# A change to a kernel

A Trainium2 kernel in Tile. Each change is traced through the code before it is run; then its result is given, and at the end why.

## The inputs

From the reference program:

~~~python
D_MODEL = 2048
BATCH = 1
SEQ = 512
DEPTH = 1
CHUNK = 64
Q_BLOCK = 128
D_MIX = D_MODEL
HGRN_WIDTH = D_MIX // 2
HGRN_DK = 128
HGRN_HEADS = HGRN_WIDTH // HGRN_DK
HGRN_DV = HGRN_WIDTH // HGRN_HEADS
FOX_WIDTH = D_MIX - HGRN_WIDTH
FOX_HEAD_DIM = 128
FOX_HEADS = FOX_WIDTH // FOX_HEAD_DIM
D_FF = ((8 * D_MODEL // 3 + 255) // 256) * 256
CONV_WIDTH = 3
EPS = 1e-6
FOX_GATE_BIAS_OFFSET = 2.0
IN_SIZES = (HGRN_HEADS * HGRN_DK, HGRN_HEADS * HGRN_DK, HGRN_WIDTH, HGRN_WIDTH,
            FOX_WIDTH, FOX_WIDTH, FOX_WIDTH, FOX_HEADS)
D_IN = sum(IN_SIZES)
kernel_name = "hymba_hgrn2_fox_convffn_block"
_drawn_inputs = setup_inputs
def setup_inputs(seed: int = 0) -> dict:
    key = jax.random.key(seed)
    ks = jax.random.split(key, 16)
    nrm = lambda k, shape, s: jax.random.normal(k, shape, jnp.float32) * s
    return {
        'x': nrm(ks[0], (BATCH, SEQ, D_MODEL), 1.0),
        'norm1_gain': 1.0 + nrm(ks[1], (DEPTH, D_MODEL), 0.02),
        'w_in': nrm(ks[2], (DEPTH, D_MODEL, D_IN), D_MODEL ** -0.5),
        'hgrn_lb_param': nrm(ks[3], (DEPTH + 1, HGRN_HEADS * HGRN_DK), 0.5),
        'hgrn_norm_gain': 1.0 + nrm(ks[4], (DEPTH, HGRN_DV), 0.02),
        'fox_gate_bias': FOX_GATE_BIAS_OFFSET + nrm(ks[5], (DEPTH, FOX_HEADS), 0.1),
        'w_out': nrm(ks[6], (DEPTH, D_MIX, D_MODEL), D_MIX ** -0.5),
        'norm2_gain': 1.0 + nrm(ks[7], (DEPTH, D_MODEL), 0.02),
        'w_ffn_gate': nrm(ks[8], (DEPTH, D_MODEL, D_FF), D_MODEL ** -0.5),
        'w_ffn_up': nrm(ks[9], (DEPTH, D_MODEL, D_FF), D_MODEL ** -0.5),
        'ffn_conv_w': nrm(ks[10], (DEPTH, CONV_WIDTH, D_FF), CONV_WIDTH ** -0.5),
        'ffn_conv_b': nrm(ks[11], (DEPTH, D_FF), 0.02),
        'w_ffn_down': nrm(ks[12], (DEPTH, D_FF, D_MODEL), D_FF ** -0.5),
        'final_norm_gain': 1.0 + nrm(ks[13], (D_MODEL,), 0.02),
    }
def setup_inputs(seed=0):
    import zlib
    import numpy as np
    out = dict(_drawn_inputs(seed))
    spreads = {}
    factors = {'norm1_gain': 2.73,
     'hgrn_norm_gain': 6.597,
     'fox_gate_bias': 3.868,
     'norm2_gain': 4.107,
     'ffn_conv_b': 6.111,
     'final_norm_gain': 2.776}
    for name, (base, spread) in spreads.items():
        noise = np.random.default_rng([zlib.crc32(name.encode()), seed]).standard_normal(out[name].shape)
        drawn = base * np.exp(spread * noise) if base else spread * noise
        out[name] = __import__('jax').numpy.asarray(drawn.astype(out[name].dtype))
    for name, factor in factors.items():
        out[name] = (out[name] * factor).astype(out[name].dtype)
    return out
~~~

## The kernel

This version passes the check below. Parts that the changes do not touch are left out, as marked.

~~~python
from contextlib import ExitStack
import concourse.bass as bass
import concourse.tile as tile
from concourse import mybir
from concourse._compat import with_exitstack
from concourse.masks import make_identity
F32 = mybir.dt.float32
F32R = mybir.dt.float32r
I32 = mybir.dt.int32
AF = mybir.ActivationFunctionType
ALU = mybir.AluOpType
AX = mybir.AxisListType
P = 128
T = 512
D = 2048
KT = D // P
NH = 8
FF = 5632
NF = FF // P
GF = 11
NG = NF // GF
EPS = 1e-6
SCALE = 128.0**-0.5
NEG = -1.0e30
RAW = 1024
PIECE = 512
NLATE = 4
ND = KT - NLATE
WOPEN = 4
FBW = 40
AHEAD = 2
WARM = 10
NPIECE_A = 72 * KT * P // PIECE
NPIECE_D = NF * KT * P // PIECE
QH = T // 2
KP = KT // 2
FORM = KP * P
LEAD = 2
DMA_SUMS = False
C_G1, C_G2, C_G3 = 0, 16, 32
C_LB = 48
C_HG = 64
C_CW = 65
C_CB = C_CW + 3 * NF
C_FB = C_CB + NF
N_C = C_FB + 1
@with_exitstack
def tile_hymba_block(ctx: ExitStack, tc: tile.TileContext, xT, wst, wgu, wdn, wfb, consts, out, out_t):
    nc = tc.nc
    v, s, pe, gp = nc.vector, nc.scalar, nc.tensor, nc.gpsimd
    pools = {}
    def opened(name, bufs, side="left", **kw):
        cm = tc.tile_pool(name=name, bufs=bufs, side=side, reuse_waits="tile", **kw)
        pools[name] = (cm, cm.__enter__())
        return pools[name][1]
    def closed(*names):
        for name in names:
            pools.pop(name)[0].__exit__(None, None, None)
    cp = opened("cp", 1)
    sm = opened("sm", 2)
    mm = opened("mm", 4, space=bass.MemoryType.PSUM)
    mx = opened("mx", 4, space=bass.MemoryType.PSUM)
    pa = opened("pa", 32)
    wr = opened("wr", 2)
    wp = opened("wp", 4)
    cm = opened("cm", 1, "right")
    po = opened("po", 34, "right")
    px = opened("px", 16, "right")
    def A(dt=F32):
        return pa.tile([P, T], dt, name="at", tag="a")
    def O(dt=F32, shape=(P, T)):
        return po.tile(list(shape), dt, name="ot", tag="o")
    def X():
        return px.tile([P, T], F32, name="xt", tag="x")
    def MM():
        return mm.tile([P, T], F32, name="mmt", tag="mm")
    def MX():
        return mx.tile([P, T], F32, name="mxt", tag="mx")
    def f32(ap):
        return ap.bitcast(F32)
    con = cp.tile([P, N_C], F32, name="con")
    s.dma_start(out=con, in_=consts)
    ones = cp.tile([P, P], F32, name="ones")
    gp.memset(ones, 1.0)
    lead = sm.tile([P, 1], F32, name="lead")
    s.activation(lead, ones[:, 0:1], AF.Copy)
    warm = MX()
    for _ in range(WARM):
        pe.matmul(warm[:, 0:P], lhsT=ones, rhs=ones, start=True, stop=True)
    ident = cp.tile([P, P], F32, name="ident")
    make_identity(nc, ident)
    onesd = cm.tile([P, P], F32R, name="onesd")
    gp.memset(f32(onesd), 1.0 / P)
    epst = cp.tile([P, 1], F32, name="epst")
    gp.memset(epst, EPS)
    causal = cm.tile([P, P], F32, name="causal")
    gp.memset(causal, 1.0)
    gp.affine_select(out=causal, in_=causal, compare_op=ALU.is_ge, fill=0.0, base=0,
                     pattern=[[1, P]], channel_multiplier=-1)
    cmask = cm.tile([P, P], F32, name="cmask")
    gp.memset(cmask, 0.0)
    gp.affine_select(out=cmask, in_=cmask, compare_op=ALU.is_ge, fill=NEG, base=0,
                     pattern=[[-1, P]], channel_multiplier=1)
    class Stream:
        def __init__(self, src, npiece, wr, wp):
            self.src, self.npiece, self.wr, self.wp = src, npiece, wr, wp
            self.n = 0
            self.made = 0
            self.parts = {}
            self.pool = None
        def make(self):
# ... lines 112 to 114 left out
            if roff == 0:
                self.raw = self.wr.tile([P, RAW], F32, name="raw", tag="raw")
# ... lines 117 to 119 left out
            if self.pool is None:
                hi = self.wp.tile([P, PIECE], F32R, name="whi", tag="whi")
                lo = self.wp.tile([P, PIECE], F32R, name="wlo", tag="wlo")
# ... lines 123 to 128 left out
        def piece(self, ahead):
            piece, off = divmod(self.n * P, PIECE)
            while self.made <= min(piece + ahead, self.npiece - 1):
                self.make()
            self.parts = {p: x for p, x in self.parts.items() if p >= piece}
            return *self.parts[piece], off
        def block(self, ahead=AHEAD):
            hi, lo, off = self.piece(ahead)
            self.n += 1
            return hi[:, off:off + P], lo[:, off:off + P]
        def four(self, ahead=AHEAD):
            hi, lo, _ = self.piece(ahead)
            self.n += 4
            return hi, lo
    ws = Stream(wst, NPIECE_A, wr, wp)
    side = []
    def run(e):
        while e[1] <= 0:
            n = next(e[0], None)
            if n is None:
                side.remove(e)
                break
            e[1] = n
    def start(gen):
        side.append([gen, 0])
        run(side[-1])
    def step():
        for e in list(side):
            e[1] -= 1
            run(e)
    def finish():
        while side:
            step()
    def mms(ps, blocks, hs, first=True, last=True, ts=slice(0, T)):
        n = len(blocks)
        for i, (k, a, b) in enumerate(blocks):
            xh, xl = hs[k]
            pe.matmul(ps, lhsT=a, rhs=xh[:, ts], start=(first and i == 0), stop=False)
            pe.matmul(ps, lhsT=a, rhs=xl[:, ts], start=False, stop=False)
            pe.matmul(ps, lhsT=b, rhs=xh[:, ts], start=False, stop=(last and i == n - 1))
    def unit(ps, ks, hs, first=True, last=True):
        for i, k in enumerate(ks):
            mms(ps, [(k, *ws.block())], hs, first and i == 0, last and i == len(ks) - 1)
            step()
    def split(src, new, scale=None):
        hi, lo = new(F32R), new(F32R)
        if scale is None:
            s.activation(hi, src, AF.Copy)
            v.tensor_tensor(lo, src, f32(hi), op=ALU.subtract)
        else:
            s.activation(hi, src, AF.Copy, scale=scale)
            v.scalar_tensor_tensor(lo, src, scale, f32(hi), op0=ALU.mult, op1=ALU.subtract)
        return hi, lo
    def square_acc(acc, src, first, eng=v):
        if first:
            s.activation(acc, src, AF.Square)
        else:
            sq = sm.tile([P, T], F32, name="sq", tag="sq")
            sq = sq[:, 0:src.shape[1]]
            s.activation(sq, src, AF.Square)
            eng.tensor_tensor(acc, acc, sq, op=ALU.add)
    def rms_stats(accs, put, gap=0):
        n = accs[0].shape[1]
        m = n // P
        if gap:
            yield gap
        st = MX()
        for i in range(m):
            for j, acc in enumerate(accs):
                pe.matmul(st[:, i:i + 1], lhsT=acc[:, i * P:(i + 1) * P], rhs=ones[:, 0:1],
                          start=(j == 0), stop=(j == len(accs) - 1))
        va = sm.tile([P, 4], F32, name="va")[:, 0:m]
        v.tensor_scalar(va, st[:, 0:m], 1.0 / D, EPS, op0=ALU.mult, op1=ALU.add)
        sd = sm.tile([P, 4], F32, name="sd")[:, 0:m]
        s.activation(sd, va, AF.Sqrt)
        r0 = sm.tile([P, 4], F32, name="r0")[:, 0:m]
        v.reciprocal(r0, sd)
        u = sm.tile([P, 4], F32, name="u")[:, 0:m]
        for i in range(m):
            r = r0[:, i:i + 1]
            v.tensor_scalar(u[:, i:i + 1], r, r, va[:, i:i + 1], op0=ALU.mult, op1=ALU.mult)
        v.tensor_scalar(u, u, -0.5, 1.5, op0=ALU.mult, op1=ALU.add)
        dg = sm.tile([P, T], F32, name="dg", tag="sq")[:, 0:n]
        for i in range(m):
            v.tensor_scalar(dg[:, i * P:(i + 1) * P], ident, u[:, i:i + 1], r0[:, i:i + 1],
                            op0=ALU.mult, op1=ALU.mult)
        if gap:
            yield gap
        bc = MX()
        pe.matmul(bc[:, 0:n], lhsT=ones, rhs=dg, start=True, stop=True)
        put(u, r0, bc[:, 0:n])
    hs = []
    acc1 = O()
    def load_x(k):
        xk = X()
        nc.sync.dma_start(out=xk, in_=xT[k * P:(k + 1) * P, :])
        hs.append(split(xk, A, con[:, C_G1 + k:C_G1 + k + 1]))
        return xk
    def v_unit(first=False):
        pss = [MM() for _ in range(4)]
        for k in range(KT):
# ... lines 230 to 242 left out
    def v_out(pss):
        vt = []
        for i in range(4):
            t = X()
            if i % 2 == 0:
                s.activation(t, pss[i], AF.Copy, scale=rt1[:, i:i + 1])
            else:
                v.tensor_scalar_mul(t, pss[i], rt1[:, i:i + 1])
            vt.append(t)
        return vt
    def v_out_split(pss):
        vt = []
        for i in range(3):
            hi = px.tile([P, T], F32R, name="xt", tag="x")
            s.activation(hi, pss[i], AF.Copy, scale=rt1[:, i:i + 1])
            lo = px.tile([P, T], F32R, name="xt", tag="x")
            v.scalar_tensor_tensor(lo, pss[i], rt1[:, i:i + 1], f32(hi), op0=ALU.mult, op1=ALU.subtract)
            vt.append((hi, lo))
        t = X()
        v.tensor_scalar_mul(t, pss[3], rt1[:, 3:4])
        vt.append(t)
        return vt
    rt1 = cp.tile([P, 4], F32, name="rt1")
    R = cp.tile([P, T], F32, name="R", tag="R")
    def put1(u, r0, bc):
        v.tensor_tensor(rt1, u, r0, op=ALU.mult)
        s.activation(R, bc, AF.Copy)
    def before(k):
        for j in range(max(2 * k - 1, 0), min(2 * k + 1, KT)):
            xs.append(load_x(j))
        if k == 12:
            start(rms_stats([acc1], put1, 7))
    def after(k):
        for j in range(max(2 * k - 8, 0), min(2 * k - 6, KT)):
            square_acc(acc1, xs[j], j == 0, gp)
# ... lines 278 to 280 left out
    lmx = cp.tile([P, NH], F32, name="lmx")
    v.tensor_tensor(lmx, lbp[:, 0, :], lbp[:, 1, :], op=ALU.max)
    le = cp.tile([P, 2, NH], F32, name="le")
# ... lines 284 to 288 left out
    lb = cp.tile([P, NH], F32, name="lb")
    v.tensor_tensor(lb, le[:, 0, :], lmx, op=ALU.mult)
    lc = cp.tile([P, NH], F32, name="lc")
    v.tensor_tensor(lc, le[:, 1, :], lmx, op=ALU.mult)
    nlc = cp.tile([P, NH], F32, name="nlc")
# ... lines 294 to 297 left out
    for nm in ("qm", "qi", "km", "ke"):
        scl[nm] = [cm.tile([P, 4, 2], F32, name=f"s{nm}{b}") for b in range(2)]
# ... lines 300 to 302 left out
    def until(st, name):
        while name not in st:
            yield 1
    def project(st, name):
        ps = MM()
        unit(ps, range(KT), hs)
        st[name] = ps
    def hgrn_mix(h, vt, st):
# ... lines 311 to 336 left out
        v.tensor_tensor(z, z, ei, op=ALU.mult)
        def scaled(src, sc):
            t = O()
            v.tensor_tensor(t.rearrange("p (c b t) -> p c b t", b=2, t=64),
                            src.rearrange("p (c b t) -> p c b t", b=2, t=64),
                            sc.unsqueeze(3).broadcast_to([P, 4, 2, 64]), op=ALU.mult)
            return t
# ... lines 344 to 351 left out
        at = O()
# ... lines 353 to 375 left out
        S = O()
# ... lines 377 to 389 left out
        parts = split(osq, O)
        yield 6
        pms = MX()
        for i, part in enumerate(parts):
# ... lines 394 to 403 left out
    def hgrn_gate(st):
        yield from until(st, "g")
        g = O()
        v.tensor_tensor(g, st["g"], R, op=ALU.mult)
        sg = O()
        s.activation(sg, g, AF.Sigmoid)
        v.tensor_tensor(g, g, sg, op=ALU.mult)
        st["gate"] = g
    def hgrn(h, vt):
        st = {}
        start(hgrn_gate(st))
        start(hgrn_mix(h, vt, st))
        for name in "zqg":
            project(st, name)
    sel = cm.tile([FBW, NH], F32R, name="sel")
    cq = cm.tile([P, 4, NH], F32, name="cq")
    wfs, c2 = [], []
    def gate_weights():
        gp.memset(f32(sel), 0.0)
        s.activation(sel[0:NH], ident[0:NH, 0:NH], AF.Copy)
        s.activation(sel[32:FBW], ident[32:FBW, 32:FBW], AF.Copy)
        for i in range(2):
            raw = sm.tile([P, 8, NH], F32, name="wf")
            gp.dma_start(out=raw, in_=wfb[:, 8 * i:8 * i + 8])
            wf = O(F32R, (P, 8, FBW))
            gp.memset(f32(wf), 0.0)
            s.activation(wf[:, :, 0:NH], raw, AF.Copy)
            v.tensor_tensor(wf[:, :, 32:FBW], raw, f32(wf[:, :, 0:NH]), op=ALU.subtract)
            wfs.append(wf)
    def O8():
        return O(F32, (NH, T))
# ... lines 435 to 456 left out
        s2 = O8()
        v.tensor_tensor(s2, ex, ex, op=ALU.mult)
# ... lines 459 to 483 left out
    def gates():
        pf = MM()
        for k in range(KT):
            for i in range(2):
                pe.matmul(pf[0:FBW], lhsT=wfs[k // 8][:, k % 8], rhs=hs[k][i],
                          start=(k == 0 and i == 0), stop=(k == KT - 1 and i == 1))
        start(gates_mix(pf))
# ... lines 491 to 498 left out
    def fox_mix(h, vt, st):
# ... lines 500 to 515 left out
        last = sm.tile([P, P], F32, name="last")
        def scores(i):
# ... lines 518 to 527 left out
            nm = sm.tile([P, 1], F32, name="nm")
            v.reduce_max(nm, t[:, 0:n], axis=AX.X, negate=True)
            rs = sm.tile([P, 1], F32, name="rs")
# ... lines 531 to 534 left out
        def turn(i, t):
            n = (i + 1) * P
            pp = MX()
            for j in range(i + 1):
                pe.transpose(pp[:, j * P:(j + 1) * P], t[:, j * P:(j + 1) * P], ident)
            for j in range(i + 1):
                src = pp[:, j * P:(j + 1) * P]
                if j == 3:
                    s.activation(last, src, AF.Copy)
                else:
                    cs = slice(i * P, n)
                    s.activation(pts[j][0][:, cs], src, AF.Copy)
                    v.tensor_tensor(pts[j][1][:, cs], src, f32(pts[j][0][:, cs]), op=ALU.subtract)
        yield 6
        ts = []
        for i in range(4):
            ts.append(scores(i))
            yield 3
            if i >= 1:
# ... lines 554 to 556 left out
        yield 5
        pout = MX()
        for j in range(3):
            hi, lo = vt[j]
            mms(pout[:, j * P:T], [(0, hi[:, vs], lo[:, vs])], [pts[j]], first=(j == 0), last=False,
                ts=slice(j * P, T))
        pe.matmul(pout[:, 3 * P:T], lhsT=vt[3][:, vs], rhs=last, start=False, stop=True)
        o = O()
        s.activation(o, pout, AF.Copy)
        oo[NH + h] = o
    def fox(h, vt):
        st = {}
        start(fox_mix(h, vt, st))
        for name in "kq":
            project(st, name)
    for half in range(2):
        vts = v_out_split(v_unit())
        for h in range(4 * half, 4 * half + 4):
            fox(h, vts)
    dr = opened("dr", 1, space=bass.MemoryType.DRAM)
    x1d = dr.tile([KT, P, T], F32, name="x1d")
    actd = dr.tile([NF, 2, P, T], F32, name="actd")
    os_ = {}
    pss = [MM() for _ in range(WOPEN)]
    for ps in pss:
        for k in range(KT - 1):
            if k not in os_:
                os_[k] = split(oo[k], A)
            unit(ps, [k], os_, first=(k == 0), last=False)
    finish()
    os_[KT - 1] = split(oo[KT - 1], A)
    closed("px", "po", "cm")
    tt = opened("tt", 1, "right")
    xr = opened("xr", 1, "right")
    NAMES = ("b11", "n2", "b21", "t3", "n1", "n4", "b22")
    forms = {n: [] for n in NAMES}
    acc2 = tt.tile([P, T], F32, name="acc2")
    def form(name, j, src):
        pool = tt if j < KP - 1 else tl
        hi = pool.tile([P, QH], F32R, name=f"{name}h{j}")
        lo = pool.tile([P, QH], F32R, name=f"{name}l{j}")
        s.activation(hi, src, AF.Copy)
        v.tensor_tensor(lo, src, f32(hi), op=ALU.subtract)
        forms[name].append((hi, lo))
    def pair_forms(j, ha, hb):
        b11, b12, b21, b22 = ha[:, 0:QH], ha[:, QH:T], hb[:, 0:QH], hb[:, QH:T]
        def temp():
            return xr.tile([P, QH], F32, name="tq", tag="tq", bufs=2)
        form("b11", j, b11)
        n1, n2 = temp(), temp()
        v.tensor_tensor(n1, b11, b12, op=ALU.subtract)
        v.scalar_tensor_tensor(n2, n1, -1.0, b22, op0=ALU.mult, op1=ALU.subtract)
        form("n1", j, n1)
        form("n2", j, n2)
        form("b21", j, b21)
        v.tensor_tensor(n2, n2, b21, op=ALU.add)
        form("n4", j, n2)
        t3 = temp()
        v.tensor_tensor(t3, b22, b12, op=ALU.subtract)
        form("t3", j, t3)
        form("b22", j, b22)
    hg = []
    def x1_out(d, ps):
        t = xr.tile([P, T], F32, name="xr", tag="xr")
        gp.dma_start(out=t, in_=xT[d * P:(d + 1) * P, :])
        v.tensor_tensor(t, t, ps, op=ALU.add)
        nc.sync.dma_start(out=x1d[d], in_=t)
        square_acc(acc2, t, d == 0)
        g = xr.tile([P, T], F32, name="hg", tag="hg", bufs=2)
        s.activation(g, t, AF.Copy, scale=con[:, C_G2 + d:C_G2 + d + 1])
        hg.append(g)
        if d % 2 and d < KT - 1:
            pair_forms(d // 2, hg[d - 1], hg[d])
    for d, ps in enumerate(pss):
        unit(ps, [KT - 1], os_, first=False)
        x1_out(d, ps)
    for d in range(WOPEN, KT):
        ps = MM()
        unit(ps, range(KT), os_)
        x1_out(d, ps)
    closed("wp", "wr", "pa")
    tl = opened("tl", 1)
    pair_forms(KP - 1, hg[-2], hg[-1])
    closed("xr")
    R2 = cp.tile([P, T], F32, name="R2", tag="R")
    nR2 = tl.tile([P, T], F32, name="nR2")
    def put2(u, r0, bc):
        s.activation(R2, bc, AF.Copy)
        s.activation(nR2, bc, AF.Copy, scale=-1.0)
    start(rms_stats([acc2], put2, 5))
    wf = opened("wf", 8)
    wh = opened("wh", LEAD + 2)
    gt = opened("gt", 1)
    ORDER = ("a11", "s2", "a12", "s3", "s1", "a22", "s4")
    raw = {}
    def W():
        return wf.tile([P, FORM], F32, name="wq", tag="wq")
    def load(f, name, q, q2=None):
        t = raw[f, name] = W()
        nc.sync.dma_start(out=t, in_=wgu[f, q])
        if q2 is not None:
            gp.dma_start(out=t, in_=wgu[f, q2], accum_op=ALU.add)
    def loads(f):
        if DMA_SUMS:
            load(f, "s1", 0, 1)
            load(f, "a11", 2)
            load(f, "s3", 0, 2)
            load(f, "a12", 3)
            load(f, "a22", 1)
        else:
            load(f, "a21", 0)
            load(f, "a22", 1)
            load(f, "a11", 2)
            load(f, "a12", 3)
    def add(f, name, x, y, into=None):
        t = raw[f, name] = W() if into is None else into
        v.tensor_tensor(t, raw[f, x], raw[f, y], op=ALU.add)
    def sums(f):
        if not DMA_SUMS:
            add(f, "s1", "a21", "a22")
            add(f, "s3", "a21", "a11", raw[f, "a21"])
        add(f, "s2", "s1", "a11")
    ready = {}
    def prepare(g):
        f, i = divmod(g, 7)
        if f >= NF:
            return
        if i == 0:
            sums(f)
            if f + 1 < NF:
                loads(f + 1)
        name = ORDER[i]
        if name == "s2":
            add(f, "s4", "s2", "a12")
        t = raw.pop((f, name))
        hi = wh.tile([P, FORM], F32R, name="fhi", tag="fhi")
        lo = wh.tile([P, FORM], F32R, name="flo", tag="flo")
        s.activation(hi, t, AF.Copy)
        v.tensor_tensor(lo, t, f32(hi), op=ALU.subtract)
        ready[g] = (hi, lo)
    def product(g, ps, first=True):
        prepare(g + LEAD)
        hi, lo = ready.pop(g)
        rhs = forms[NAMES[g % 7]]
        for j in range(KP):
            a, b = hi[:, j * P:(j + 1) * P], lo[:, j * P:(j + 1) * P]
            th, tl = rhs[j]
            kw = {"skip_group_check": not first}
            pe.matmul(ps, lhsT=a, rhs=th, start=(first and j == 0), stop=False, **kw)
            pe.matmul(ps, lhsT=a, rhs=tl, start=False, stop=False, **kw)
            pe.matmul(ps, lhsT=b, rhs=th, start=False, stop=(j == KP - 1), **kw)
            step()
    def half(pool):
        return pool.tile([P, QH], F32, name="pq", tag="mm" if pool is mm else "mx")
    def G(name, shape=(P, T), dt=F32):
        return gt.tile(list(shape), dt, name=name, tag=name)
    def glu(f):
        cw = con[:, C_CW + 3 * f:C_CW + 3 * f + 3]
        g = 7 * f
        L, H = slice(0, QH), slice(QH, T)
        x, y, z, w = half(mm), half(mx), half(mm), half(mx)
        p1, u2, u3 = (G(n, (P, QH)) for n in ("p1", "u2", "u3"))
        a, uu = G("a"), G("uu")
        product(g, x)
        s.activation(p1, x, AF.Copy)
        product(g + 1, y)
        v.tensor_tensor(u2, p1, y, op=ALU.add)
        product(g + 2, x, first=False)
        s.activation(a[:, L], x, AF.Copy)
        product(g + 3, y, first=False)
        v.tensor_tensor(u3, p1, y, op=ALU.add)
        product(g + 4, z)
        v.tensor_tensor(uu[:, H], u3, z, op=ALU.add)
        product(g + 5, w)
        v.tensor_tensor(uu[:, L], u3, w, op=ALU.subtract)
        product(g + 6, z, first=False)
        v.tensor_tensor(a[:, H], u2, z, op=ALU.add)
        v.tensor_tensor(a, a, R2, op=ALU.mult)
        t = G("t")
        s.activation(t, a, AF.Identity, scale=cw[:, 2:3], bias=con[:, C_CB + f:C_CB + f + 1])
        v.scalar_tensor_tensor(t[:, 1:T], a[:, 0:T - 1], cw[:, 1:2], t[:, 1:T], op0=ALU.mult, op1=ALU.add)
        v.scalar_tensor_tensor(t[:, 2:T], a[:, 0:T - 2], cw[:, 0:1], t[:, 2:T], op0=ALU.mult, op1=ALU.add)
        v.tensor_tensor(uu, uu, nR2, op=ALU.mult)
        s.activation(t, t, AF.Silu)
        v.tensor_tensor(uu, uu, t, op=ALU.mult)
        hi, lo = G("ah", dt=F32R), G("al", dt=F32R)
        s.activation(hi, uu, AF.Copy)
        v.tensor_tensor(lo, uu, f32(hi), op=ALU.subtract)
        for i, part in enumerate((hi, lo)):
            nc.sync.dma_start(out=actd[f, i], in_=f32(part))
    loads(0)
    for g in range(LEAD):
        prepare(g)
    for f in range(NF):
        glu(f)
    closed("gt", "wh", "wf", "tl", "tt")
    wr = opened("wr", 3)
    wp = opened("wp", 4)
    pq = opened("pq", 81, "right")
    ws = Stream(wdn, NPIECE_D, wr, wp)
    def O(dt=F32, shape=(P, T)):
        return pq.tile(list(shape), dt, name="ot", tag="q")
    A = X = O
    def acts_of(f):
        parts = (O(F32R), O(F32R))
        for i, part in enumerate(parts):
            gp.dma_start(out=f32(part), in_=actd[f, i])
        return parts
    acts = [acts_of(f) for f in range(GF)]
    x1 = []
    for d in range(KT):
        t = X()
        gp.dma_start(out=t, in_=x1d[d])
        x1.append(t)
    for g in range(NG - 1):
        nxt = []
        for d in range(KT):
            ps = MX()
            unit(ps, range(GF), acts)
            v.tensor_tensor(x1[d], x1[d], ps, op=ALU.add)
            if d < GF:
                nxt.append(acts_of((g + 1) * GF + d))
        acts = nxt
    x1t, g3 = [], O()
    def turn_late():
        dg = sm.tile([P, T], F32, name="dg", tag="sq")
        for j in range(NLATE):
            v.tensor_scalar_mul(dg[:, j * P:(j + 1) * P], ident, con[:, C_G3 + ND + j:C_G3 + ND + j + 1])
        for i in range(4):
            pt = MX()
            for j in range(NLATE):
                pe.transpose(pt[:, j * P:(j + 1) * P], x1[ND + j][:, i * P:(i + 1) * P], ident)
            t = O()
            s.activation(t, pt, AF.Copy)
            x1t.append(t)
            yield 3
        pg = MX()
        pe.matmul(pg, lhsT=ones, rhs=dg, start=True, stop=True)
        s.activation(g3, pg, AF.Copy)
    start(turn_late())
    acc3 = O()
    for d in range(ND):
        ps = MX()
        unit(ps, range(GF), acts)
        v.tensor_tensor(x1[d], x1[d], ps, op=ALU.add)
        square_acc(acc3, x1[d], d == 0)
        if d == ND - 2:
            ws.pool = O
    late = [ws.four() for _ in range(GF)]
    part = sm.tile([P, 4], F32, name="part")
    def sums3():
        yield 5
        st = MX()
        for i in range(4):
            pe.matmul(st[:, i:i + 1], lhsT=acc3[:, i * P:(i + 1) * P], rhs=ones[:, 0:1], start=True, stop=True)
        v.tensor_scalar(part, st[:, 0:4], 1.0 / D, EPS, op0=ALU.mult, op1=ALU.add)
    def gained(i):
        ys = {}
        for d in range(0, ND, 4):
            ys[d] = A().rearrange("p (j t) -> p j t", j=4)
            for j in range(4):
                s.activation(ys[d][:, j], x1[d + j][:, i * P:(i + 1) * P], AF.Copy,
                             scale=con[:, C_G3 + d + j:C_G3 + d + j + 1])
        return ys
    def norm(i, ps, ys, gap):
        ts = slice(i * P, (i + 1) * P)
        z = x1t[i]
        v.tensor_tensor(z, z, ps, op=ALU.add)
        sq = A()
        va, sd, r, u = (sm.tile([P, 1], F32, name=n, tag=n) for n in ("va", "sd", "r0", "u"))
        s.activation(sq, z, AF.Square, accum_out=va)
        v.tensor_scalar(va, va, 1.0 / D, part[:, i:i + 1], op0=ALU.mult, op1=ALU.add)
        s.activation(sd, va, AF.Sqrt)
        v.reciprocal(r, sd)
        v.tensor_scalar(u, r, r, va, op0=ALU.mult, op1=ALU.mult)
        v.tensor_scalar(u, u, -0.5, 1.5, op0=ALU.mult, op1=ALU.add)
        dg = sm.tile([P, P], F32, name="dg", tag="sq")
        v.tensor_scalar(dg, ident, u, r, op0=ALU.mult, op1=ALU.mult)
        v.tensor_tensor(u, u, r, op=ALU.mult)
        v.scalar_tensor_tensor(z, z, u, g3, op0=ALU.mult, op1=ALU.mult)
        nc.sync.dma_start(out=out_t[ts, :], in_=z)
        if gap:
            yield gap
        bc = MX()[:, 0:P]
        pe.matmul(bc, lhsT=ones, rhs=dg, start=True, stop=True)
        for d, y in ys.items():
            v.tensor_tensor(y, y, bc.unsqueeze(1).broadcast_to([P, 4, P]), op=ALU.mult)
            nc.sync.dma_start(out=out[d * P:(d + 4) * P, ts].rearrange("(j p) t -> p j t", p=P), in_=y)
    start(sums3())
    for i in range(4):
        ys = gained(i)
        ps = MX()
        for k, (hi, lo) in enumerate(late):
            xh, xl = (x[:, i * P:(i + 1) * P] for x in acts[k])
            pe.matmul(ps, lhsT=xh, rhs=hi, start=(k == 0), stop=False)
            pe.matmul(ps, lhsT=xl, rhs=hi, start=False, stop=False)
            pe.matmul(ps, lhsT=xh, rhs=lo, start=False, stop=(k == GF - 1))
            step()
        start(norm(i, ps, ys, 6 if i < 3 else 0))
    finish()
    closed("pq", "wp", "wr", "dr", "mx", "mm", "sm", "cp")
def _weights(w_in, w_out, w_gate, w_up, w_down):
    import numpy as np
    def cols(w, c0, n):
        return w[:, c0:c0 + n].reshape(-1, P, n).transpose(1, 0, 2).reshape(P, -1)
    W = 1024
    parts = []
    for half in range(2):
        parts.append(cols(w_in, 2 * W + half * 512, 512))
        for h in range(4 * half, 4 * half + 4):
            parts += [cols(w_in, c * W + h * P, P) for c in (1, 0, 3)]
    for half in range(2):
        parts.append(cols(w_in, 6 * W + half * 512, 512))
        for h in range(4 * half, 4 * half + 4):
            parts += [cols(w_in, c * W + h * P, P) for c in (5, 4)]
    last = D - P
    parts += [cols(w_out[:last], d * P, P) for d in range(WOPEN)]
    parts += [cols(w_out[last:], d * P, P) for d in range(WOPEN)]
    parts += [cols(w_out, d * P, P) for d in range(WOPEN, KT)]
    head, parts = parts, []
    for g in range(NG):
        rows = w_down[g * GF * P:(g + 1) * GF * P]
        nd = KT if g + 1 < NG else ND
        parts += [cols(rows, d * P, P) for d in range(nd)]
        parts += [cols(rows, nd * P, D - nd * P)] if nd < KT else []
    def rows_of(parts):
        n = sum(p.shape[1] for p in parts) // RAW
        flat = np.concatenate(parts, axis=1)
        return np.ascontiguousarray(flat.reshape(P, n, RAW).transpose(1, 0, 2))
    wgu = np.stack([w.reshape(KP, 2, P, NF, P).transpose(3, 1, 2, 0, 4) for w in (w_up, w_gate)], axis=1)
    return rows_of(head), np.ascontiguousarray(wgu.reshape(NF, 4, P, FORM)), rows_of(parts)
def kernel(**inputs):
    import numpy as np
    import concourse.bacc as bacc
    from concourse.bass_utils import run_bass_kernel_spmd
    a = {k: np.asarray(x) for k, x in inputs.items()}
    w_in = a["w_in"][0]
    wst, wgu, wdn = _weights(w_in, a["w_out"][0], a["w_ffn_gate"][0], a["w_ffn_up"][0], a["w_ffn_down"][0])
    arrays = {
        "xT": np.ascontiguousarray(a["x"][0].T),
        "wst": wst, "wgu": wgu, "wdn": wdn,
        "wfb": np.ascontiguousarray(w_in[:, 7168:7176].reshape(KT, P, NH).transpose(1, 0, 2)),
    }
    con = np.zeros((P, N_C), np.float32)
    con[:, C_G1:C_G1 + 16] = a["norm1_gain"][0].reshape(KT, P).T
    con[:, C_G2:C_G2 + 16] = a["norm2_gain"][0].reshape(KT, P).T
    con[:, C_G3:C_G3 + 16] = a["final_norm_gain"].reshape(KT, P).T
    con[:, C_LB:C_LB + 16] = a["hgrn_lb_param"].reshape(2, NH, P).transpose(2, 0, 1).reshape(P, 16)
    con[:, C_HG] = a["hgrn_norm_gain"][0]
    con[:, C_CW:C_CW + 3 * NF] = a["ffn_conv_w"][0].reshape(3, NF, P).transpose(2, 1, 0).reshape(P, 3 * NF)
    con[:, C_CB:C_CB + NF] = a["ffn_conv_b"][0].reshape(NF, P).T
    con[0:NH, C_FB] = a["fox_gate_bias"][0]
    arrays["consts"] = con
    nc = bacc.Bacc("TRN2", target_bir_lowering=False, num_devices=1)
    aps = [nc.dram_tensor(n, arrays[n].shape, F32, kind="ExternalInput").ap() for n in ("xT", "wst", "wgu", "wdn", "wfb", "consts")]
    y = nc.dram_tensor("yT", (ND * P, T), F32, kind="ExternalOutput").ap()
    yt = nc.dram_tensor("y", (T, NLATE * P), F32, kind="ExternalOutput").ap()
    with tile.TileContext(nc) as tc:
        tile_hymba_block(tc, *aps, y, yt)
    r = run_bass_kernel_spmd(nc, [arrays], core_ids=[0])
    return np.concatenate([r.results[0]["yT"].T, r.results[0]["y"]], axis=1)[None]
~~~

## The check

Each version is built for the chip and then run in the instruction-level simulator with its race detector on. The run must end, and the outputs must be finite and agree with the reference within bounds. A version can fail by a data race, a semaphore race, a deadlock, NaN or inf, wrong values, a read of memory that it has not written, or a refusal by the build. The simulator fills memory that was never written with NaN and refuses most reads of bytes that still belong to an earlier tile. Tile gives a tile its slot at its first write; tiles of one tag take their slots in the order in which the code first writes them, while other ready work may be reordered; a deadlock over slots is found when the kernel is built.

## Change 1, to the kernel above

~~~diff
--- before.py
+++ after.py
@@ -17,8 +17,6 @@
 NH = 8
 FF = 5632
 NF = FF // P
-GF = 11
-NG = NF // GF
 EPS = 1e-6
 SCALE = 128.0**-0.5
 NEG = -1.0e30
@@ -31,12 +29,13 @@
 AHEAD = 2
 WARM = 10
 NPIECE_A = 72 * KT * P // PIECE
-NPIECE_D = NF * KT * P // PIECE
 QH = T // 2
 KP = KT // 2
-FORM = KP * P
 LEAD = 2
-DMA_SUMS = False
+FL = 4
+NPIECE_D = FL * KT * P // PIECE
+CHUNKS = (7, 7, 6)
+NPAIR = sum(CHUNKS)
 C_G1, C_G2, C_G3 = 0, 16, 32
 C_LB = 48
 C_HG = 64
@@ -45,7 +44,7 @@
 C_FB = C_CB + NF
 N_C = C_FB + 1
 @with_exitstack
-def tile_hymba_block(ctx: ExitStack, tc: tile.TileContext, xT, wst, wgu, wdn, wfb, consts, out, out_t):
+def tile_hymba_block(ctx: ExitStack, tc: tile.TileContext, xT, wst, wgu, wd7, wdn, wfb, consts, out, out_t):
     nc = tc.nc
     v, s, pe, gp = nc.vector, nc.scalar, nc.tensor, nc.gpsimd
     pools = {}
@@ -575,7 +574,8 @@
             fox(h, vts)
     dr = opened("dr", 1, space=bass.MemoryType.DRAM)
     x1d = dr.tile([KT, P, T], F32, name="x1d")
-    actd = dr.tile([NF, 2, P, T], F32, name="actd")
+    actd = dr.tile([FL, 2, P, T], F32, name="actd")
+    formd = dr.tile([7, NPAIR, 2, P, QH], F32, name="formd")
     os_ = {}
     pss = [MM() for _ in range(WOPEN)]
     for ps in pss:
@@ -589,32 +589,40 @@
     tt = opened("tt", 1, "right")
     xr = opened("xr", 1, "right")
     NAMES = ("b11", "n2", "b21", "t3", "n1", "n4", "b22")
-    forms = {n: [] for n in NAMES}
-    acc2 = tt.tile([P, T], F32, name="acc2")
-    def form(name, j, src):
-        pool = tt if j < KP - 1 else tl
-        hi = pool.tile([P, QH], F32R, name=f"{name}h{j}")
-        lo = pool.tile([P, QH], F32R, name=f"{name}l{j}")
-        s.activation(hi, src, AF.Copy)
-        v.tensor_tensor(lo, src, f32(hi), op=ALU.subtract)
-        forms[name].append((hi, lo))
-    def pair_forms(j, ha, hb):
-        b11, b12, b21, b22 = ha[:, 0:QH], ha[:, QH:T], hb[:, 0:QH], hb[:, QH:T]
-        def temp():
-            return xr.tile([P, QH], F32, name="tq", tag="tq", bufs=2)
-        form("b11", j, b11)
+    BUFS = 2 * max(CHUNKS)
+    acc2 = tt.tile([P, T], F32, name="acc2", tag="acc")
+    def T7(name):
+        return tt.tile([P, QH], F32R, name=name, tag=name, bufs=BUFS)
+    def seven(b, temp, put):
+        (b11, b12), (b21, b22) = b
+        put("b11", b11)
         n1, n2 = temp(), temp()
         v.tensor_tensor(n1, b11, b12, op=ALU.subtract)
         v.scalar_tensor_tensor(n2, n1, -1.0, b22, op0=ALU.mult, op1=ALU.subtract)
-        form("n1", j, n1)
-        form("n2", j, n2)
-        form("b21", j, b21)
+        put("n1", n1)
+        put("n2", n2)
+        put("b21", b21)
         v.tensor_tensor(n2, n2, b21, op=ALU.add)
-        form("n4", j, n2)
+        put("n4", n2)
         t3 = temp()
         v.tensor_tensor(t3, b22, b12, op=ALU.subtract)
-        form("t3", j, t3)
-        form("b22", j, b22)
+        put("t3", t3)
+        put("b22", b22)
+    def halves(a, b):
+        return [[t[:, 0:QH], t[:, QH:T]] for t in (a, b)]
+    hforms = {n: [] for n in NAMES}
+    def pair_forms(j, ha, hb):
+        def temp():
+            return xr.tile([P, QH], F32, name="tq", tag="tq", bufs=2)
+        def put(name, src):
+            if j < max(CHUNKS):
+                hi, lo = T7(name), T7(name)
+            else:
+                hi, lo = (tl.tile([P, QH], F32R, name=f"{name}{x}") for x in "hl")
+            s.activation(hi, src, AF.Copy)
+            v.tensor_tensor(lo, src, f32(hi), op=ALU.subtract)
+            hforms[name].append((hi, lo))
+        seven(halves(ha, hb), temp, put)
     hg = []
     def x1_out(d, ps):
         t = xr.tile([P, T], F32, name="xr", tag="xr")
@@ -638,98 +646,121 @@
     tl = opened("tl", 1)
     pair_forms(KP - 1, hg[-2], hg[-1])
     closed("xr")
+    wf = opened("wf", 7, "right")
+    wh = opened("wh", LEAD + 2, "right")
     R2 = cp.tile([P, T], F32, name="R2", tag="R")
-    nR2 = tl.tile([P, T], F32, name="nR2")
+    nR2 = tt.tile([P, T], F32, name="nR2", tag="acc")
     def put2(u, r0, bc):
         s.activation(R2, bc, AF.Copy)
         s.activation(nR2, bc, AF.Copy, scale=-1.0)
     start(rms_stats([acc2], put2, 5))
-    wf = opened("wf", 8)
-    wh = opened("wh", LEAD + 2)
     gt = opened("gt", 1)
     ORDER = ("a11", "s2", "a12", "s3", "s1", "a22", "s4")
-    raw = {}
-    def W():
-        return wf.tile([P, FORM], F32, name="wq", tag="wq")
-    def load(f, name, q, q2=None):
-        t = raw[f, name] = W()
-        nc.sync.dma_start(out=t, in_=wgu[f, q])
-        if q2 is not None:
-            gp.dma_start(out=t, in_=wgu[f, q2], accum_op=ALU.add)
-    def loads(f):
-        if DMA_SUMS:
-            load(f, "s1", 0, 1)
-            load(f, "a11", 2)
-            load(f, "s3", 0, 2)
-            load(f, "a12", 3)
-            load(f, "a22", 1)
-        else:
-            load(f, "a21", 0)
-            load(f, "a22", 1)
-            load(f, "a11", 2)
-            load(f, "a12", 3)
-    def add(f, name, x, y, into=None):
-        t = raw[f, name] = W() if into is None else into
-        v.tensor_tensor(t, raw[f, x], raw[f, y], op=ALU.add)
-    def sums(f):
-        if not DMA_SUMS:
-            add(f, "s1", "a21", "a22")
-            add(f, "s3", "a21", "a11", raw[f, "a21"])
-        add(f, "s2", "s1", "a11")
-    ready = {}
-    def prepare(g):
-        f, i = divmod(g, 7)
-        if f >= NF:
-            return
-        if i == 0:
-            sums(f)
-            if f + 1 < NF:
-                loads(f + 1)
-        name = ORDER[i]
-        if name == "s2":
-            add(f, "s4", "s2", "a12")
-        t = raw.pop((f, name))
-        hi = wh.tile([P, FORM], F32R, name="fhi", tag="fhi")
-        lo = wh.tile([P, FORM], F32R, name="flo", tag="flo")
-        s.activation(hi, t, AF.Copy)
-        v.tensor_tensor(lo, t, f32(hi), op=ALU.subtract)
-        ready[g] = (hi, lo)
-    def product(g, ps, first=True):
-        prepare(g + LEAD)
-        hi, lo = ready.pop(g)
-        rhs = forms[NAMES[g % 7]]
-        for j in range(KP):
-            a, b = hi[:, j * P:(j + 1) * P], lo[:, j * P:(j + 1) * P]
-            th, tl = rhs[j]
+    L, H = slice(0, QH), slice(QH, T)
+    class Seven:
+        def __init__(self):
+            self.units = []
+            self.raw = {}
+            self.ready = {}
+            self.at = 0
+        def add(self, src, n, dma_sums):
+            self.units.append((src, n, dma_sums))
+        def tile(self, u, name):
+            t = self.raw[u, name] = wf.tile([P, self.units[u][1] * P], F32, name="wq", tag="wq")
+            return t
+        def loads(self, u):
+            src, n, dma_sums = self.units[u]
+            def load(name, q, q2=None):
+                t = self.tile(u, name)
+                nc.sync.dma_start(out=t, in_=src[q])
+                if q2 is not None:
+                    gp.dma_start(out=t, in_=src[q2], accum_op=ALU.add)
+            if dma_sums:
+                load("s1", 0, 1)
+                load("a11", 2)
+                load("s3", 0, 2)
+                load("a12", 3)
+                load("a22", 1)
+            else:
+                for q, name in enumerate(("a21", "a22", "a11", "a12")):
+                    load(name, q)
+        def sum(self, u, name, x, y, into=None):
+            if into is None:
+                t = self.tile(u, name)
+            else:
+                t = self.raw[u, name] = self.raw.pop((u, into))
+            x, y = (t if n == into else self.raw[u, n] for n in (x, y))
+            v.tensor_tensor(t, x, y, op=ALU.add)
+        def prepare(self, g):
+            u, i = divmod(g, 7)
+            if u >= len(self.units):
+                return
+            if i == 0:
+                if u == 0:
+                    self.loads(0)
+                if not self.units[u][2]:
+                    self.sum(u, "s1", "a21", "a22")
+                    self.sum(u, "s3", "a21", "a11", into="a21")
+                self.sum(u, "s2", "s1", "a11")
+                if u + 1 < len(self.units):
+                    self.loads(u + 1)
+            if i == 1:
+                self.sum(u, "s4", "s2", "a12")
+            t = self.raw.pop((u, ORDER[i]))
+            n = self.units[u][1] * P
+            hi = wh.tile([P, n], F32R, name="fhi", tag="fhi")
+            lo = wh.tile([P, n], F32R, name="flo", tag="flo")
+            s.activation(hi, t, AF.Copy)
+            v.tensor_tensor(lo, t, f32(hi), op=ALU.subtract)
+            self.ready[g] = (hi, lo)
+        def product(self, ps, forms, first=True):
+            g = self.at
+            self.at += 1
+            for x in range(g + LEAD + 1):
+                if x >= g and x not in self.ready:
+                    self.prepare(x)
+            hi, lo = self.ready.pop(g)
+            rhs = forms[NAMES[g % 7]]
+            n = self.units[g // 7][1]
             kw = {"skip_group_check": not first}
-            pe.matmul(ps, lhsT=a, rhs=th, start=(first and j == 0), stop=False, **kw)
-            pe.matmul(ps, lhsT=a, rhs=tl, start=False, stop=False, **kw)
-            pe.matmul(ps, lhsT=b, rhs=th, start=False, stop=(j == KP - 1), **kw)
-            step()
+            for j in range(n):
+                a, b = hi[:, j * P:(j + 1) * P], lo[:, j * P:(j + 1) * P]
+                th, tl_ = rhs[j]
+                pe.matmul(ps, lhsT=a, rhs=th, start=(first and j == 0), stop=False, **kw)
+                pe.matmul(ps, lhsT=a, rhs=tl_, start=False, stop=False, **kw)
+                pe.matmul(ps, lhsT=b, rhs=th, start=False, stop=(j == n - 1), **kw)
+                step()
+    sv = Seven()
+    for f in range(NF):
+        sv.add([wgu[f, q] for q in range(4)], KP, True)
+    at = 0
+    for n in CHUNKS:
+        for m in range(KP):
+            sv.add([wd7[m, q, :, at * P:(at + n) * P] for q in range(4)], n, False)
+        at += n
     def half(pool):
         return pool.tile([P, QH], F32, name="pq", tag="mm" if pool is mm else "mx")
-    def G(name, shape=(P, T), dt=F32):
-        return gt.tile(list(shape), dt, name=name, tag=name)
+    def G(name, shape=(P, T), dt=F32, **kw):
+        return gt.tile(list(shape), dt, name=name, tag=name, **kw)
+    uus = []
     def glu(f):
         cw = con[:, C_CW + 3 * f:C_CW + 3 * f + 3]
-        g = 7 * f
-        L, H = slice(0, QH), slice(QH, T)
         x, y, z, w = half(mm), half(mx), half(mm), half(mx)
         p1, u2, u3 = (G(n, (P, QH)) for n in ("p1", "u2", "u3"))
-        a, uu = G("a"), G("uu")
-        product(g, x)
+        a, uu = G("a"), G("uu", bufs=2)
+        sv.product(x, hforms)
         s.activation(p1, x, AF.Copy)
-        product(g + 1, y)
+        sv.product(y, hforms)
         v.tensor_tensor(u2, p1, y, op=ALU.add)
-        product(g + 2, x, first=False)
+        sv.product(x, hforms, first=False)
         s.activation(a[:, L], x, AF.Copy)
-        product(g + 3, y, first=False)
+        sv.product(y, hforms, first=False)
         v.tensor_tensor(u3, p1, y, op=ALU.add)
-        product(g + 4, z)
+        sv.product(z, hforms)
         v.tensor_tensor(uu[:, H], u3, z, op=ALU.add)
-        product(g + 5, w)
+        sv.product(w, hforms)
         v.tensor_tensor(uu[:, L], u3, w, op=ALU.subtract)
-        product(g + 6, z, first=False)
+        sv.product(z, hforms, first=False)
         v.tensor_tensor(a[:, H], u2, z, op=ALU.add)
         v.tensor_tensor(a, a, R2, op=ALU.mult)
         t = G("t")
@@ -739,44 +770,79 @@
         v.tensor_tensor(uu, uu, nR2, op=ALU.mult)
         s.activation(t, t, AF.Silu)
         v.tensor_tensor(uu, uu, t, op=ALU.mult)
-        hi, lo = G("ah", dt=F32R), G("al", dt=F32R)
-        s.activation(hi, uu, AF.Copy)
-        v.tensor_tensor(lo, uu, f32(hi), op=ALU.subtract)
-        for i, part in enumerate((hi, lo)):
-            nc.sync.dma_start(out=actd[f, i], in_=f32(part))
-    loads(0)
-    for g in range(LEAD):
-        prepare(g)
+        if f >= 2 * NPAIR:
+            hi, lo = G("ah", dt=F32R), G("al", dt=F32R)
+            s.activation(hi, uu, AF.Copy)
+            v.tensor_tensor(lo, uu, f32(hi), op=ALU.subtract)
+            for i, part in enumerate((hi, lo)):
+                nc.sync.dma_start(out=actd[f - 2 * NPAIR, i], in_=f32(part))
+            return
+        uus.append(uu)
+        if f % 2 == 0:
+            return
+        def put(name, src):
+            hi, lo = G("of", (P, QH), F32R, bufs=6), G("of", (P, QH), F32R, bufs=6)
+            s.activation(hi, src, AF.Copy)
+            v.tensor_tensor(lo, src, f32(hi), op=ALU.subtract)
+            for i, part in enumerate((hi, lo)):
+                nc.sync.dma_start(out=formd[NAMES.index(name), f // 2, i], in_=f32(part))
+        seven(halves(*uus), lambda: G("tq", (P, QH), bufs=2), put)
+        uus.clear()
     for f in range(NF):
         glu(f)
-    closed("gt", "wh", "wf", "tl", "tt")
-    wr = opened("wr", 3)
-    wp = opened("wp", 4)
-    pq = opened("pq", 81, "right")
+    closed("gt", "tl")
+    xp = opened("xp", 1)
+    gt = opened("gt", 1)
+    x1 = []
+    at = 0
+    for c, n in enumerate(CHUNKS):
+        dforms = {}
+        for i, name in enumerate(NAMES):
+            dforms[name] = []
+            for p in range(at, at + n):
+                parts = (T7(name), T7(name))
+                for k, part in enumerate(parts):
+                    nc.sync.dma_start(out=f32(part), in_=formd[i, p, k])
+                dforms[name].append(parts)
+        at += n
+        for m in range(KP):
+            if c == 0:
+                for d in (2 * m, 2 * m + 1):
+                    x1.append(xp.tile([P, T], F32, name=f"x1_{d}"))
+                    gp.dma_start(out=x1[d], in_=x1d[d])
+            xe, xo = x1[2 * m], x1[2 * m + 1]
+            x, y, z, w = half(mm), half(mx), half(mm), half(mx)
+            p1, u2, u3 = (G(n_, (P, QH)) for n_ in ("p1", "u2", "u3"))
+            sv.product(x, dforms)
+            s.activation(p1, x, AF.Copy)
+            sv.product(y, dforms)
+            v.tensor_tensor(u2, p1, y, op=ALU.add)
+            v.tensor_tensor(xe[:, H], xe[:, H], u2, op=ALU.add)
+            sv.product(x, dforms, first=False)
+            v.tensor_tensor(xe[:, L], xe[:, L], x, op=ALU.add)
+            sv.product(y, dforms, first=False)
+            v.tensor_tensor(u3, p1, y, op=ALU.add)
+            xv = xo.rearrange("p (b t) -> p b t", b=2)
+            v.tensor_tensor(xv, xv, u3.unsqueeze(1).broadcast_to([P, 2, QH]), op=ALU.subtract)
+            sv.product(z, dforms)
+            v.tensor_tensor(xo[:, H], xo[:, H], z, op=ALU.subtract)
+            sv.product(w, dforms)
+            v.tensor_tensor(xo[:, L], xo[:, L], w, op=ALU.add)
+            sv.product(z, dforms, first=False)
+            v.tensor_tensor(xe[:, H], xe[:, H], z, op=ALU.add)
+    closed("gt", "wh", "wf", "tt")
+    wr = opened("wr", 3, "right")
+    wp = opened("wp", 4, "right")
+    pq = opened("pq", 44, "right")
     ws = Stream(wdn, NPIECE_D, wr, wp)
     def O(dt=F32, shape=(P, T)):
         return pq.tile(list(shape), dt, name="ot", tag="q")
-    A = X = O
-    def acts_of(f):
-        parts = (O(F32R), O(F32R))
-        for i, part in enumerate(parts):
-            gp.dma_start(out=f32(part), in_=actd[f, i])
-        return parts
-    acts = [acts_of(f) for f in range(GF)]
-    x1 = []
-    for d in range(KT):
-        t = X()
-        gp.dma_start(out=t, in_=x1d[d])
-        x1.append(t)
-    for g in range(NG - 1):
-        nxt = []
-        for d in range(KT):
-            ps = MX()
-            unit(ps, range(GF), acts)
-            v.tensor_tensor(x1[d], x1[d], ps, op=ALU.add)
-            if d < GF:
-                nxt.append(acts_of((g + 1) * GF + d))
-        acts = nxt
+    A = O
+    acts = []
+    for f in range(FL):
+        acts.append((O(F32R), O(F32R)))
+        for i, part in enumerate(acts[-1]):
+            nc.sync.dma_start(out=f32(part), in_=actd[f, i])
     x1t, g3 = [], O()
     def turn_late():
         dg = sm.tile([P, T], F32, name="dg", tag="sq")
@@ -797,12 +863,12 @@
     acc3 = O()
     for d in range(ND):
         ps = MX()
-        unit(ps, range(GF), acts)
+        unit(ps, range(FL), acts)
         v.tensor_tensor(x1[d], x1[d], ps, op=ALU.add)
         square_acc(acc3, x1[d], d == 0)
         if d == ND - 2:
             ws.pool = O
-    late = [ws.four() for _ in range(GF)]
+    late = [ws.four() for _ in range(FL)]
     part = sm.tile([P, 4], F32, name="part")
     def sums3():
         yield 5
@@ -850,11 +916,11 @@
             xh, xl = (x[:, i * P:(i + 1) * P] for x in acts[k])
             pe.matmul(ps, lhsT=xh, rhs=hi, start=(k == 0), stop=False)
             pe.matmul(ps, lhsT=xl, rhs=hi, start=False, stop=False)
-            pe.matmul(ps, lhsT=xh, rhs=lo, start=False, stop=(k == GF - 1))
+            pe.matmul(ps, lhsT=xh, rhs=lo, start=False, stop=(k == FL - 1))
             step()
         start(norm(i, ps, ys, 6 if i < 3 else 0))
     finish()
-    closed("pq", "wp", "wr", "dr", "mx", "mm", "sm", "cp")
+    closed("pq", "wp", "wr", "xp", "dr", "mx", "mm", "sm", "cp")
 def _weights(w_in, w_out, w_gate, w_up, w_down):
     import numpy as np
     def cols(w, c0, n):
@@ -874,27 +940,29 @@
     parts += [cols(w_out[last:], d * P, P) for d in range(WOPEN)]
     parts += [cols(w_out, d * P, P) for d in range(WOPEN, KT)]
     head, parts = parts, []
-    for g in range(NG):
-        rows = w_down[g * GF * P:(g + 1) * GF * P]
-        nd = KT if g + 1 < NG else ND
-        parts += [cols(rows, d * P, P) for d in range(nd)]
-        parts += [cols(rows, nd * P, D - nd * P)] if nd < KT else []
+    rows = w_down[2 * NPAIR * P:]
+    parts += [cols(rows, d * P, P) for d in range(ND)]
+    parts += [cols(rows, ND * P, D - ND * P)]
     def rows_of(parts):
         n = sum(p.shape[1] for p in parts) // RAW
         flat = np.concatenate(parts, axis=1)
         return np.ascontiguousarray(flat.reshape(P, n, RAW).transpose(1, 0, 2))
     wgu = np.stack([w.reshape(KP, 2, P, NF, P).transpose(3, 1, 2, 0, 4) for w in (w_up, w_gate)], axis=1)
-    return rows_of(head), np.ascontiguousarray(wgu.reshape(NF, 4, P, FORM)), rows_of(parts)
+    wgu = np.ascontiguousarray(wgu.reshape(NF, 4, P, KP * P))
+    wd7 = w_down[:2 * NPAIR * P].reshape(NPAIR, 2, P, KP, 2, P)
+    wd7 = np.stack([wd7[:, k, :, :, d] for d in (1, 0) for k in (0, 1)])
+    wd7 = np.ascontiguousarray(wd7.transpose(3, 0, 2, 1, 4).reshape(KP, 4, P, NPAIR * P))
+    return rows_of(head), wgu, wd7, rows_of(parts)
 def kernel(**inputs):
     import numpy as np
     import concourse.bacc as bacc
     from concourse.bass_utils import run_bass_kernel_spmd
     a = {k: np.asarray(x) for k, x in inputs.items()}
     w_in = a["w_in"][0]
-    wst, wgu, wdn = _weights(w_in, a["w_out"][0], a["w_ffn_gate"][0], a["w_ffn_up"][0], a["w_ffn_down"][0])
+    wst, wgu, wd7, wdn = _weights(w_in, a["w_out"][0], a["w_ffn_gate"][0], a["w_ffn_up"][0], a["w_ffn_down"][0])
     arrays = {
         "xT": np.ascontiguousarray(a["x"][0].T),
-        "wst": wst, "wgu": wgu, "wdn": wdn,
+        "wst": wst, "wgu": wgu, "wd7": wd7, "wdn": wdn,
         "wfb": np.ascontiguousarray(w_in[:, 7168:7176].reshape(KT, P, NH).transpose(1, 0, 2)),
     }
     con = np.zeros((P, N_C), np.float32)
@@ -908,7 +976,7 @@
     con[0:NH, C_FB] = a["fox_gate_bias"][0]
     arrays["consts"] = con
     nc = bacc.Bacc("TRN2", target_bir_lowering=False, num_devices=1)
-    aps = [nc.dram_tensor(n, arrays[n].shape, F32, kind="ExternalInput").ap() for n in ("xT", "wst", "wgu", "wdn", "wfb", "consts")]
+    aps = [nc.dram_tensor(n, arrays[n].shape, F32, kind="ExternalInput").ap() for n in ("xT", "wst", "wgu", "wd7", "wdn", "wfb", "consts")]
     y = nc.dram_tensor("yT", (ND * P, T), F32, kind="ExternalOutput").ap()
     yt = nc.dram_tensor("y", (T, NLATE * P), F32, kind="ExternalOutput").ap()
     with tile.TileContext(nc) as tc:
~~~

### Trace

1. Hunks in order.
 - Constants: `DMA_SUMS` is replaced by a flag per unit; `FL=4`, `CHUNKS=(7,7,6)`, `NPAIR=20`, and `NPIECE_D` = 4·16·128/512 = 16.
 - DRAM: `actd` shrinks to 4 tiles; `formd` [7,20,2,P,QH] and input `wd7` are new.
 - `tt`: seven tags of 14 buffers; `acc2` and `nR2` share tag `acc`, one buffer.
 - `wf` goes from 8 to 7 buffers and `wh` keeps 4 per tag; both move to the right side.
 - Class `Seven` replaces `loads`, `sums`, `prepare` and `product`. The 44 FFN units run with `dma_sums` True, the 24 down units with False.
 - `glu` writes forms of activation pairs to `formd`; a new down loop works over `xp`, `gt` and the `tt` tags.
 - The tail works on 4 activation tiles from a 44-buffer `pq`; the host builds `wd7`.

2. Pool stacks. Left: cp, sm, tl, gt; then gt and tl close, and xp and gt open. Right: tt, xr; xr closes before wf and wh open. `closed("gt","wh","wf","tt")` closes the right side from the top. The last close takes pq, wp, wr on the right and xp on the left. Each side is last-in first-out.

3. Space in the `glu` phase.
 - tt: 7·14·1024 + 2048 = 102400. tl: 14·1024 = 14336. wf: 7·4096 = 28672. wh: 8·4096 = 32768.
 - gt: p1/u2/u3 3072, a 2048, uu 4096, t 2048, ah/al 4096, of 6144, tq 2048, total 23552.
 - Sum: 201728 bytes. The Trainium skill's SBUF page gives about 208 KiB usable, which leaves about 11,100 for cp and sm.
 - cp as printed: con 992, ones 512, ident 512, R 2048, small tiles 256, total 4320. sm: sq 4096, last 1024, wf 512, small ones 512, total 6144. Together 10464.
 - The margin is about 600 bytes, less whatever small tiles the omitted lines hold. The passing x1 phase uses 200704 (pa 65536, wr 8192, wp 16384, tt 102400, xr 8192), so it only proves cp + sm ≤ about 12,100. A fit is likely but not proven.

4. Does `nR2` in tag `acc` overwrite `acc2` too early? `put2` writes it after the statistics matmuls have been issued, and those are the last readers of `acc2`. Its slot comes at that write, so Tile orders it behind them. `rms_stats` waits 5 and 5 steps and `product` makes 8 steps, so `put2` runs inside the second product, ahead of `v.tensor_tensor(a, a, R2, ...)`.

5. Algebra of the down part. `wd7` stacks (d=1,k=0), (1,1), (0,0), (0,1), which are a21, a22, a11, a12. In `glu` the a2x row appears negated (`uu`, multiplied by `nR2`): H = u3+z, L = u3−w. The down loop subtracts u3 from both halves of `xo`, subtracts z from H and adds w to L. `xe` gets x on L and u2+z on H. The signs agree.

6. First-product priming: g=0 prepares 0, 1 and 2, then one more unit of work per product. `loads(0)` runs inside `prepare(0)` before the sums, so every key of `raw` exists before its `pop`.

7. Slots of tag `wq`, all 4096 bytes, 7 of them. First writes in code order for unit 0, flag True:
 - `loads(0)`: s1, a11, s3, a12, a22 (tiles 1 to 5).
 - `prepare(0)`: `self.sum(u, "s2", "s1", "a11")` writes s2 (tile 6).
 - Still in `prepare(0)`: `self.loads(u + 1)` writes s1', a11', s3', a12', a22' (tiles 7 to 11).
 - `prepare(1)`: `self.sum(u, "s4", "s2", "a12")` writes s4 (tile 12).
 Tile 12 needs five earlier tiles released. Which ones can be released without s4?

8. Releases one at a time, letting ready work move ahead as far as it can.
 - s1' takes the seventh slot.
 - a11 is free after the s2 sum and its own hi/lo: a11' takes it.
 - s3 is read only by `prepare(3)`, which can run because `wh` has four slots per tag: s3' takes it.
 - s1 is free after `prepare(4)`, once product 0 frees a `wh` slot: a12' takes it.
 - a22 is free after `prepare(5)`: a22' takes it.
 - s4 now needs a slot. Tiles held: s2, a12, s1', a11', s3', a12', a22', seven in all.
 s2 and a12 are both operands of the s4 sum, so neither is released before s4 is written.

9. Can a tile of unit 1 be released instead? a11' and s1' are read by the sum for s2', whose destination is a later tile of the same tag than s4. s3', a12' and a22' need the conversions of g = 10, 9 and 12, whose `fhi`/`flo` tiles come after those of g = 6 in their tags, and g = 6 converts s4 itself. Every release leads back to s4.

10. Does this count also condemn the passing code, which would show the rule misapplied? There each unit loads four tiles and writes s1 and s2, with s3 in the place of a21. Once s3, s1, a22 and a11 are released, what must be held is s2, a12, four loads and s4: 7, against `opened("wf", 8)`. That fits. With the flag True the same count is 2 + 5 + 1 = 8, against `opened("wf", 7, "right")`. One slot is missing, and the two edits together cause it: a fifth prefetched tile and one buffer less.

11. Could s4 take a22's slot ahead of a22'? Tiles of one tag get their first writes in code order, and a22' is written by a load emitted in `prepare(0)`, ahead of the s4 sum in `prepare(1)`. That closes the escape.

12. Down units (flag False): held at s4 are s2, a12, four loads and s4, which is 7 of 7, so those would go through. The last FFN unit prefetches only four tiles. The shortage belongs to units followed by a True unit, from unit 0 on.

13. Remaining places.
 - `gp.dma_start(..., accum_op=ALU.add)` is on GpSimd, where the skill's DMA page requires accumulation, and is ordered by Tile behind the sync load of the same tile.
 - `formd` and `x1d` are Tile DRAM tiles, written before they are read.
 - The `T7` refills wait only on products emitted earlier.
 - Tail: pieces 0 to 11 feed d=0..11, and pieces 12 to 15 are the four `late` ones. Live `pq` tiles stay under 44.
 - `make` and the omitted mixers are left out and not judged.

14. Weighing. The slot cycle in tag `wq` holds on every allowed order, in the first unit, and the build's slot allocation should find it. The narrow SBUF margin of step 3 is the only rival and seems to fit. Forecast: a deadlock over the seven `wf` slots, with s4 of unit 0 waiting behind the prefetch of unit 1.

Verdict before the run: it deadlocks (chance of passing: 7 in 100).

### Result

The version deadlocked.

~~~text
DeadlockException: Deadlock detected!
Tile wq_7621 (needed by I-7622, InstTensorTensor from kernel.py::693) is waiting for a slot of tag 'wq' (without tag= or offset=, a tile's tag is its name) of pool 'wf' (bufs=7); all of that tag's slots are held by wq_7599, wq_7603, wq_7605, wq_7608, wq_7610, wq_7613, wq_7615.
If the tiles on a line above must be live at the same time, raise bufs= for their tag or give some of them another tag.
  line 982, in kernel: with tile.TileContext(nc) as tc:
~~~

## Trying a fix

Steps 7 to 11 found it: `wq_7621` is s4 of the first unit, and the message's seven holders match step 8's s2, a12 and five prefetched tiles. The s4 sum has to take its slot before `self.loads(u + 1)`; an eighth buffer would cost 4096 bytes against step 3's margin of about 600.

~~~diff
--- before.py
+++ after.py
@@ -703,8 +703,7 @@
                     self.sum(u, "s3", "a21", "a11", into="a21")
                 self.sum(u, "s2", "s1", "a11")
+                self.sum(u, "s4", "s2", "a12")
                 if u + 1 < len(self.units):
                     self.loads(u + 1)
-            if i == 1:
-                self.sum(u, "s4", "s2", "a12")
             t = self.raw.pop((u, ORDER[i]))
             n = self.units[u][1] * P
~~~

Every unit now writes exactly seven tiles before the next unit's first load: five loads, s2 and s4, or four loads, s1, s2 and s4. Each is released by its own conversion, which needs no later `wq` tile, so no cycle remains. No space is added. Left over are the narrow SBUF margin of the `glu` phase and faults of the down part that the deadlock hid, such as rounding; both look less likely than a pass. Chance of passing: 80 in 100.

The patched version read memory that it had not written, or went out of bounds.

~~~text
RuntimeError: Attempt to read data for sbuf tensor part_24722 (id: 3918) accessed memory that's uninitialized
~~~

### A second try, on top of the first

The first fault is gone: the build passed, and the simulator reached the tail. The message names `part_24722`, the tile `part`, read unwritten. Its only write stands in `sums3`, after `yield 5`. Its reader, the second `v.tensor_scalar` of `va`, stands in `norm` before that generator's yield. `start(norm(...))` for i=0 follows one pass over `late`, with one `step()` each. Change 1 cut `late` from GF=11 to FL=4 entries, so `norm` runs after 4 steps and `sums3` at the fifth. The repair must emit the write within four steps: `yield FL`. The other gap, 6 in `norm`, is harmless: norms start at steps 4, 8, 12 and 16 and the first three resume at 10, 14 and 18, so at most two `dg` tiles are live in tag `sq`.

~~~diff
--- before.py
+++ after.py
@@ -871,5 +871,5 @@
     part = sm.tile([P, 4], F32, name="part")
     def sums3():
-        yield 5
+        yield FL
         st = MX()
         for i in range(4):
~~~

At the fourth `step()` the counter of `sums3` reaches zero and `part` is written before `norm` for i=0 is started. `acc3` is complete by then, and the `mx` tag holds only `ps` and `st`, two of four buffers, since `turn_late` ended long before. No space is added. Not yet shown is the accuracy of the down part, whose outputs were never compared, and any race near the end. Chance of passing: 88 in 100.

The patched version passed the check.

The run confirms both repairs together on the simulator, not on a chip. Each cures its fault. The first gives up the seventh slot as room for an early prefetched tile: s4 takes it, and the loads wait for conversions. The cause misplaces the reader of `part`: `v.tensor_scalar(va, va, 1.0 / D, part[:, i:i + 1], ...)` is the first `v.tensor_scalar` in `norm`, not the second. `yield FL` was not tested alone.

## Why change 1 failed

Deadlock: tiles of one tag get slots in the code order of their first writes, a rule stated with the check. A tile emitted after a prefetch therefore needs a slot beyond those of its live operands and of the prefetch, where none of these can be released without it. Before the change, four prefetched tiles and eight buffers protected s4: the count was 7.

Unwritten read: a generator started with `start` emits its code after its yield only once that many `step()` calls have passed, and code that is traced earlier reads whatever is there. Tile orders accesses by the order in which they are traced, so a write that is traced after its read cannot feed it. Before the change the first pass over `late` made `GF = 11` steps, more than the 5 that `sums3` waited. The repaired gap equals the length of that pass, so the write is traced in its last `step()`, ahead of `norm` for i=0.

On a chip. The build stops while the instructions are being ordered, so no program exists and nothing reaches a chip.

The trace in hindsight. The forecast was right, by the real cause. Steps 7 to 9 decided it: the tiles in order, the four releases plus the free seventh slot, then no release left that does not need s4. Step 11 closed the escape through a22's slot, and step 10 tested the count on the older kernel.

Step 14 is wrong to call the SBUF margin the only rival. Step 13 missed another one in the tail, where it counted pieces and live tiles but not the steps of `sums3` against those before `norm` for i=0. The first try missed it too and showed it only by its run.

The patched version keeps the same pools and buffer counts, so its pass settles step 3's open doubt about space. It also bears out the signs of step 5.

To carry over. When a prefetch gains a tile or its pool loses a buffer, count at each later first write of the same tag the operands still needed, the tiles already prefetched and the new tile, against `bufs`. A result emitted after the prefetch cannot take a slot ahead of it. When a loop gets shorter, recount each gap given in its steps.
